# A change to a kernel

A Trainium2 kernel in Tile. Each change is traced through the code before it is run; then its result is given, and at the end why.

## The inputs

From the reference program:

~~~python
D_MODEL = 1024
BATCH = 1
SEQ = 1024
DEPTH = 1
DEC_BATCH = 8
DEC_SEQ = 4
PAST_LEN = 8192
PAGE_SIZE = 128
A_WIDTH = D_MODEL // 2
A_GROUPS = 4
A_GROUP_DIM = A_WIDTH // A_GROUPS
CHUNK = 128
B_HEADS = 8
HEAD_DIM = 64
B_WIDTH = B_HEADS * HEAD_DIM
KV_HEADS = 2
GQA = B_HEADS // KV_HEADS
BLOCK = 64
N_SELECT = 16
WINDOW = 512
CMP_HIDDEN = HEAD_DIM
N_KV_SLOTS = 6
N_PAGED_SLOTS = 4
QBLOCK = 128
D_FF = ((8 * D_MODEL // 3) + 127) // 128 * 128
CONV_W = 3
EPS = 1e-6
NEG = -1e30
FORCE_SCORE = 1e4
PAD_POS = -(2 ** 30)
KV_COLS = N_KV_SLOTS * KV_HEADS * HEAD_DIM
IN_COLS = 2 * A_WIDTH + B_WIDTH + KV_COLS + 3 * B_HEADS + 2 * D_MODEL
SPLIT_IDX = (2 * A_WIDTH, 2 * A_WIDTH + B_WIDTH, 2 * A_WIDTH + B_WIDTH + KV_COLS,
             2 * A_WIDTH + B_WIDTH + KV_COLS + 3 * B_HEADS)
kernel_name = "hybrid_gmlp_nsa_convffn_adaln_step"
~~~

The reference program's inputs, by name, type and shape:

~~~text
x_prompt: float32 [1, 1024, 1024]
x_sample: float32 [8, 4, 1024]
cache_kv: float32 [1, 640, 128, 4, 2, 64]
state_kv_win: float32 [1, 8, 512, 2, 2, 64]
state_ffn_conv: float32 [1, 8, 2, 5632]
page_table: int32 [8, 64]
c_prompt: float32 [1, 1024]
c_sample: float32 [8, 1024]
w_ada: float32 [1, 1024, 6144]
b_ada: float32 [1, 6144]
g_norm1: float32 [1, 1024]
w_in: float32 [1, 1024, 4376]
ln_v_g: float32 [1, 512]
ln_v_b: float32 [1, 512]
w_spatial: float32 [1, 4, 128, 128]
b_spatial: float32 [1, 4, 128]
cmp_pe: float32 [1, 2, 64, 64]
cmp_w1: float32 [1, 2, 64, 64, 64]
cmp_b1: float32 [1, 2, 64]
cmp_w2: float32 [1, 2, 64, 64]
cmp_b2: float32 [1, 2, 64]
w_branch_a: float32 [1, 512, 1024]
w_branch_b: float32 [1, 512, 1024]
w_out: float32 [1, 1024, 1024]
g_norm2: float32 [1, 1024]
w_up: float32 [1, 1024, 5632]
w_conv: float32 [1, 3, 5632]
b_conv: float32 [1, 5632]
w_down: float32 [1, 2816, 1024]
g_final: float32 [1024]
~~~

## The kernel

This version passes the check below. Parts that the changes do not touch are left out, as marked.

~~~python
from contextlib import ExitStack
import concourse.bass as bass
import concourse.tile as tile
from concourse import mybir
F32 = mybir.dt.float32
F32R = mybir.dt.float32r
BF = mybir.dt.bfloat16
I32 = mybir.dt.int32
AF = mybir.ActivationFunctionType
OP = mybir.AluOpType
AX = mybir.AxisListType
PSUM = bass.MemoryType.PSUM
R = 1056
NP = 1024
CH = ((0, 384), (384, 768), (768, 1056))
HR, HB = 528, 264
EPS = 1e-6
NEG = -1e30
AHEAD = 2
US = 2265
S2, S3 = 4, 2
EARLY = 8
TILES = (4, 5, 1, 6, 0, 7, 2, 3)
YP = (0, 1, 3, 5, 7), (2, 5)
VD = (0, 2, 4, 6, 8)
SCALE = {1: "dppd", 2: "ppddppdd"}
THIRD = (0, 1)
PAIRS = (0, 4, 1, 5, 2, 6, 3, 7) + tuple(range(8, 22))
class TP:
    count = 0
    def __init__(self, pool):
        self.pool = pool
    def __call__(self, shape, dt=F32, tag=None, bufs=None):
        TP.count += 1
        kw = {"name": f"t{TP.count}"}
        if tag is not None:
            kw["tag"] = tag
            kw["bufs"] = bufs
        return self.pool.tile(shape, dt, **kw)
    def release(self):
        self.pool.release()
def step_kernel(tc, A):
    nc = tc.nc
    sync, act, dve, pool, pe = nc.sync, nc.scalar, nc.vector, nc.gpsimd, nc.tensor
    spent = [0]
    def mm(out, lhsT, rhs, start, stop, skip=False):
        m, n = lhsT.shape[-1], rhs.shape[-1] if len(rhs.shape) == 2 else rhs.shape[-1] * rhs.shape[-2]
        spent[0] += n * m * 4 / 128 if lhsT.dtype == F32 else n
        return pe.matmul(out, lhsT, rhs, start=start, stop=stop, skip_group_check=skip)
    def turned_by(out, x):
        spent[0] += 240
        return pe.transpose(out, x, ident)
    def behind(ins):
        queue = ExitStack()
        for i in ins:
            queue.enter_context(tc.issue_after(i.ins))
        return queue
    def new_pool(name, side=None):
        kw = {} if side is None else {"side": side}
        return TP(tc.alloc_tile_pool(name=name, bufs=1, reuse_waits="tile", **kw))
    dram = TP(tc.alloc_tile_pool(name="dram", bufs=1, space=bass.MemoryType.DRAM))
    def psum_pool(n):
        return TP(tc.alloc_tile_pool(name=f"psum{n}", bufs=1, reuse_waits="tile", space=PSUM))
    psum = psum_pool(0)
    def pA():
        return psum([128, 512], F32, "A", 4)
    def pT():
        return psum([128, 512], F32, "T", 2)
    def pU():
        return psum([128, 512], F32, "U", 2)
    def pD():
        return psum([128, 2, 512], F32, "D", 2)
    def pM():
        return psum([128, 512], F32, "M", 4)
    C = new_pool("consts")
    C2 = new_pool("consts2", "right")
    S = new_pool("slots")
    NS = 24
    def slot(dt=F32):
        return S([128, R], dt, "S", NS)
# ... lines 81 to 111 left out
    def tmpi(shape, dt=F32):
        p, n = shape
        if room[0] % R + n > R:
            room[0] += -room[0] % R
        at = room[0]
        room[0] += n
        t = scratch[at // R][0:p, at % R:at % R + n]
        return t if dt == F32 else t.bitcast(dt)
    pi = tmpi([128, 1], I32)
    pool.iota(pi, pattern=[[0, 1]], base=0, channel_multiplier=1)
    ci = tmpi([128, 128], I32)
    pool.iota(ci, pattern=[[1, 128]], base=0, channel_multiplier=0)
    def part(shift, mask):
        a = tmpi([128, 1], I32)
        dve.tensor_scalar(a, pi, shift, mask, op0=OP.logical_shift_right, op1=OP.bitwise_and)
        f = tmpi([128, 1])
        dve.tensor_copy(f, a)
        return f
    def col(shift, mask, n=128):
        a = tmpi([128, n], I32)
        dve.tensor_scalar(a, ci[:, 0:n], shift, mask, op0=OP.logical_shift_right, op1=OP.bitwise_and)
        f = tmpi([128, n])
        dve.tensor_copy(f, a)
        return f
    p_t, p_b4, p_g, p_h = part(2, 3), part(5, 3), part(0, 3), part(4, 1)
    p_raw, p_q = part(0, 127), part(2, 31)
    c_q, c_j = col(2, 31), col(0, 3)
    grp = C2([128, 128])
    dve.tensor_scalar(grp, c_q, p_q, None, op0=OP.is_equal)
# ... lines 141 to 156 left out
    dve.tensor_scalar(old_win, old_win, -1.0, -NEG, op0=OP.add, op1=OP.mult)
    c_b4, c_t = col(5, 3), col(2, 3)
    c_bt = tmpi([128, 128])
    dve.tensor_scalar(c_bt, c_b4, 4.0, None, op0=OP.mult)
# ... lines 161 to 166 left out
    head01 = C2([128, 8])
    c_raw = col(0, 127)
    dve.tensor_scalar(head01, c_raw[:, 0:8], p_head, None, op0=OP.is_equal)
    tri32 = C2([128, 32])
# ... lines 171 to 174 left out
    W = new_pool("weights", "right")
    wq, RAWS = sync, 4
    R1 = new_pool("r1", "right")
    R0 = new_pool("r0")
    hblk = R1([32, 2, 64])
    pool.memset(hblk, 1.0)
    pool.affine_select(out=hblk, in_=hblk, pattern=[[-16, 2], [0, 64]], compare_op=OP.is_ge,
                       fill=0.0, base=0, channel_multiplier=1)
    pool.affine_select(out=hblk, in_=hblk, pattern=[[16, 2], [0, 64]], compare_op=OP.is_ge,
                       fill=0.0, base=15, channel_multiplier=-1)
    cT = R0([128, 8, 9])
    sync.dma_start(cT, A["cT"])
    X = R0([128, 8, R])
    xs = [X[:, k] for k in range(8)]
    def x_load(c):
        a, b = CH[c]
        for k in (0, 4):
            sync.dma_start(X[:, k:k + 4, a:b], A["xT"][k:k + 4, :, a:b].rearrange("k p r -> p k r"))
    x_load(0)
    bada = C2([128, 48])
# ... lines 195 to 198 left out
    dve.memset(sc, 0.0)
    th = R0([128, 8, 9])
    act.activation(th, cT, AF.Tanh, scale=0.5)
    dve.tensor_scalar(th, th, 0.5, 0.5, op0=OP.mult, op1=OP.add)
    dve.tensor_tensor(sc[:, :, 0:9], th, cT, op=OP.mult)
    mod = C([128, 48, 9])
    WP = 524
    def ada_load(ch, raw, per, queue):
        tiles = []
        for p0 in range(0, 8, per):
            t = raw()
            queue.dma_start(t, A["w_ada"][ch][:, p0 * 512:(p0 + per) * 512])
            tiles.append(t)
        return tiles
    def ada_chunk(ch, tiles, per, own, bank, bank2):
        ps = bank()
# ... lines 215 to 221 left out
        pt = bank2()
        v = pt[:, 0:64].rearrange("p (f c) -> p f c", c=16)
        for f in range(4):
            mm(v[:, f, 0:9], modev[:, f * 128:(f + 1) * 128], rep[:, 0:9], True, True)
        dve.tensor_tensor(mod[:, ch * 4:ch * 4 + 4], v[:, :, 0:9],
                          bada[:, ch * 4:ch * 4 + 4, None].to_broadcast([128, 4, 9]), op=OP.add)
    def mod_scale(which, norm, f=0, n=8):
        m = C([128, n, 9])
        dve.tensor_scalar(m, mod[:, which * 8 + f:which * 8 + f + n], 1.0, None, op0=OP.add)
        dve.tensor_tensor(m, m, g123[:, norm, f:f + n, None].to_broadcast([128, n, 9]), op=OP.mult)
        return m
    def row_sums(pv, ts):
        w = ts[0].shape[1]
        for i in range(-(-w // 128)):
            n = min(128, w - 128 * i)
            for k, t in enumerate(ts):
                m = mm(pv[0:n, i:i + 1], t[:, 128 * i:128 * i + n], ones, k == 0, k == len(ts) - 1)
        return m
    def rstd_rows(acc, a, b, pv=None):
# ... lines 241 to 255 left out
        for i in range(nt):
            n = min(128, w - 128 * i)
            m2 = pe.transpose(pr[:, 128 * i:128 * i + n], y[0:n, i:i + 1].to_broadcast([n, 128]), ident[0:n, 0:n])
        return pr[:, 0:w], m1, m2
    roots = []
    def newton_rsqrt(v, n):
        y = C([128, n], F32, f"rs_y{n}", 3)
        t = C([128, n], F32, f"rs_t{n}", 3)
        act.activation(t, v, AF.Sqrt)
        dve.reciprocal(y, t)
        dve.tensor_tensor(t, y, v, op=OP.mult)
        dve.scalar_tensor_tensor(t, t, -0.5, y, op0=OP.mult, op1=OP.mult)
        roots.append(dve.scalar_tensor_tensor(y, t, 1.5, y, op0=OP.add, op1=OP.mult))
        return y
    def modulate(t, f, scale, shift, a, b, eng=dve):
        e = min(b, NP) - a
        act.activation(t[:, 0:e], t[:, 0:e], AF.Identity, scale=scale[:, f, 0:1], bias=shift[:, f, 0:1])
        if b > NP:
            ts = t[:, e:b - a].rearrange("p (b t) -> p b t", t=4)
            eng.tensor_tensor(ts, ts, scale[:, f, 1:9, None].to_broadcast([128, 8, 4]), op=OP.mult)
            eng.tensor_tensor(ts, ts, shift[:, f, 1:9, None].to_broadcast([128, 8, 4]), op=OP.add)
    def split(t, hi, lo):
        act.copy(hi, t)
        dve.tensor_tensor(lo, t, hi.bitcast(F32), op=OP.subtract)
    RB = R0([128, R])
    def x_stats(c):
        a, b = CH[c]
        sq = [R0([128, 384], F32, "sq", 8)[:, 0:b - a] for k in range(8)]
        for k in range(8):
            act.activation(sq[k], xs[k][:, a:b], AF.Square)
            if k:
                dve.tensor_tensor(sq[0], sq[0], sq[k], op=OP.add)
        pv = pT()
        row_sums(pv, sq[0:1])
        act.copy(RB[:, a:b], rstd_rows(None, a, b, pv)[0])
    def x_mult(c):
        a, b = CH[c]
        for k in range(8):
            (pool if k % 3 == 2 else dve).tensor_tensor(xs[k][:, a:b], xs[k][:, a:b], RB[:, a:b], op=OP.mult)
    def wload(src, n):
        raw = W([128, WP], F32, "raw", RAWS)[:, 0:n]
        wq.dma_start(raw, src)
        hi = W([128, WP], F32R, "hi", 4)[:, 0:n]
        lo = W([128, WP], F32R, "lo", 4)[:, 0:n]
        split(raw, hi, lo)
        return hi, lo
    def rows_weights(ch):
        return [wload(A["w_rows"][ch][:, p0 * 262:(p0 + 2) * 262], 524) for p0 in range(0, 8, 2)]
    half = lambda: slot()[:, 0:1024]
    def ada_early(chunks):
        for ch in chunks:
            for _ in ada_chunk(ch, early[ch], 2, lambda: slot()[:, 0:512], pU, pT):
                pass
    early = {ch: ada_load(ch, half, 2, sync) for ch in (2, 3)}
    wr = rows_weights(2)
    for c in (1, 2):
        x_load(c)
    early |= {ch: ada_load(ch, half, 2, sync) for ch in (0, 1)}
    x_stats(0)
    x_mult(0)
    ada_early((2, 3))
    for c in (1, 2):
        x_stats(c)
        x_mult(c)
    ptab = C2([8, 64], I32)
    act.dma_start(ptab, A["pt"])
    dve.tensor_scalar(ptab, ptab, 0, 639, op0=OP.max, op1=OP.min)
    w1s = [slot() for _ in range(4)]
    for i in range(4):
        sync.dma_start(w1s[i][:, 0:1024], A["w1"][:, i * 8:(i + 1) * 8].rearrange("p d c -> p (d c)"))
    pec = R1([128, 32, 2])
    act.dma_start(pec, A["pe"])
    w2 = C2([128, 2, 64])
    dve.memset(w2, 0.0)
    for s in range(2):
        act.dma_start(w2[64 * s:64 * s + 64, s], A["w2"][64 * s:64 * s + 64])
    b1 = C2([128, 1])
    act.dma_start(b1, A["b1"])
    b2k = C2([128, 1])
    for h in range(2):
        act.dma_start(b2k[64 * h:64 * h + 64], A["b2"][0:64])
    b2v = C2([128, 2, 64])
    act.dma_start(b2v, bass.AP(tensor=A["b2"].tensor, offset=A["b2"].offset + 64, ap=[[0, 128], [0, 2], [1, 64]]))
    wq = act
    A1 = [mod_scale(1, 0, f, 4) for f in (0, 4)]
    B1 = mod[:, 0:8]
    hh = [slot(F32R) for _ in range(8)]
    hl = [slot(F32R) for _ in range(8)]
    def scaled_tile(k, a, b):
        t, hi = xs[k][:, a:b], hh[k][:, a:b]
        col = A1[k // 4][:, k % 4, 0:1]
        act.activation(hi, t, AF.Copy, scale=col)
        dve.scalar_tensor_tensor(hl[k][:, a:b], t, col, hi.bitcast(F32), op0=OP.mult, op1=OP.subtract)
    def h_tile(k, a, b):
        t = xs[k][:, a:b]
        e = min(b, NP) - a
        if k % 3 == 1:
            act.activation(t[:, 0:e], t[:, 0:e], AF.Identity, scale=A1[k // 4][:, k % 4, 0:1], bias=B1[:, k, 0:1])
        else:
            dve.tensor_scalar(t[:, 0:e], t[:, 0:e], A1[k // 4][:, k % 4, 0:1], B1[:, k, 0:1], op0=OP.mult, op1=OP.add)
        if b > NP:
            ts = t[:, e:b - a].rearrange("p (b t) -> p b t", t=4)
            dve.tensor_tensor(ts, ts, A1[k // 4][:, k % 4, 1:9, None].to_broadcast([128, 8, 4]), op=OP.mult)
            dve.tensor_tensor(ts, ts, B1[:, k, 1:9, None].to_broadcast([128, 8, 4]), op=OP.add)
        hi = act.copy(hh[k][:, a:b], t)
        return hi, (pool if k % 3 == 2 else dve).tensor_tensor(hl[k][:, a:b], t, hh[k][:, a:b].bitcast(F32),
                                                                 op=OP.subtract)
    def weights_t(src, K):
        hi, lo = [], []
        for p0 in range(0, K, 4):
            n = min(4, K - p0)
            a, b = wload(src[:, p0 * 128:(p0 + n) * 128], n * 128)
            for i in range(n):
                hi.append(a[:, i * 128:(i + 1) * 128])
                lo.append(b[:, i * 128:(i + 1) * 128])
        return hi, lo
    def products(w, xh, xl, a, b, evac, behind=(), bank=pA):
        ps = bank()[:, 0:b - a]
        K = len(xh)
        for k in reversed(range(K)):
            with ExitStack() as queue:
                for step, ins in behind:
                    if K - 1 - k >= step:
                        queue.enter_context(tc.issue_after(ins.ins))
                mm(ps, w[0][k], xh[k][:, a:b], k == K - 1, False)
                mm(ps, w[0][k], xl[k][:, a:b], False, False)
                mm(ps, w[1][k], xh[k][:, a:b], False, k == 0)
        evac(a, b, ps)
    def dense(src, K, xh, xl, evac, load_weights=weights_t):
        w = load_weights(src, K)
        for a, b in CH:
            products(w, xh, xl, a, b, evac)
    def after(t):
        dve.tensor_copy(t[0:1, 0:1], G[0:1, 6, 12:13])
        return t
    G = C2([128, 9, 24])
    vs_new = C2([128, 256])
    dve.memset(vs_new, 0.0)
    def rows(ch, steps=[(tt, k) for tt in range(9) for k in range(8)]):
        hi, lo = [], []
        for a, b in wr:
            for i in range(2):
                hi.append(a[:, i * 262:(i + 1) * 262])
                lo.append(b[:, i * 262:(i + 1) * 262])
        banks = {}
        for tt, k in steps:
            n = 128 if tt < 8 else 32
            c0 = tt * 128
            x0 = min(c0, R - 128)
            if k == 0:
                banks[tt] = pA()[:, 0:262]
            ps = banks[tt]
            mm(ps, hh[k][:, x0:x0 + 128], hi[k], k == 0, False)
            mm(ps, hh[k][:, x0:x0 + 128], lo[k], False, False)
            mm(ps, hl[k][:, x0:x0 + 128], hi[k], False, k == 7)
            if k < 7:
                continue
            ps = ps[c0 - x0:128]
            if ch != 2 or tt == 8:
                dve.tensor_copy(G[0:n, tt, 6 * ch:6 * ch + 6], ps[:, 256:262])
            if ch < 2:
                if ch == 0 and tt in VD:
                    dve.tensor_copy(vn[tt][:, ch * 256:(ch + 1) * 256], ps[:, 0:256])
                else:
                    act.copy(vn[tt][:, ch * 256:(ch + 1) * 256], ps[:, 0:256])
                if ch == 1:
                    act.activation(vn[tt], vn[tt], AF.Gelu_apprx_tanh)
                continue
            if ch == 2 and tt < 8:
                unshifted.append(R0([128, 384], F32, "sq", 8)[:, 0:262])
                act.copy(unshifted[-1], ps)
                continue
            rk = R1([128, 256], F32, "rk", 3)[0:n]
            act.copy(rk, ps[:, 0:256])
            pool.dma_start(A["o_rows"][ch - 2][c0:c0 + n], rk)
            if ch == 3 and tt == 8:
                dve.tensor_copy(vs_new[0:32], rk)
    unshifted = []
    def shift_rows():
        bh, bl = R1([128, 8], F32R), R1([128, 8], F32R)
        split(B1[:, :, 0], bh, bl)
        ps = pA()[:, 0:262]
        for k in range(8):
            a, b = wr[k // 2]
            c = 262 * (k % 2)
            hi, lo = (t[:, k:k + 1].to_broadcast([128, 128]) for t in (bh, bl))
            mm(ps, hi, a[:, c:c + 262], k == 0, False)
            mm(ps, hi, b[:, c:c + 262], False, False)
            mm(ps, lo, a[:, c:c + 262], False, k == 7)
        for tt, rk in enumerate(unshifted):
            dve.tensor_tensor(rk, rk, ps, op=OP.add)
            dve.tensor_copy(G[:, tt, 12:18], rk[:, 256:262])
            pool.dma_start(A["o_rows"][0][128 * tt:128 * tt + 128], rk[:, 0:256])
            v = rk[:, 0:256].rearrange("p (s h e d) -> p s h e d", s=2, h=2, e=2)
            for be in range(2):
                for dh in range(2):
                    (dve if dh else pool).tensor_copy(
                        xb[64 * dh:64 * dh + 64, :, :, 2 * tt + be, :].rearrange("p d s h -> p s h d"),
                        v[64 * be:64 * be + 64, :, :, dh, :])
    LATE = 9
    KC, VC = slot(), slot()
    kc_of = lambda b: KC[:, b * 128:(b + 1) * 128]
    vc_of = lambda b: VC[:, b * 128:(b + 1) * 128]
    def w1(d, s):
        return w1s[d // 8][:, (d % 8) * 128 + 64 * s:(d % 8) * 128 + 64 * s + 64]
    b1t = C2([128, 1])
    pages, starts, freed = ([], [], []), [], {}
    def load_pages(items, after=None, share=(1, 4, 6), depth=2):
        for n in range(0, len(items), 4):
            i = items[n][2]
            own = 2 if share == "pool" and n == 12 else int(len(starts) % 8 in share) if share != "pool" else 0
            queue, kind = ((sync, mybir.EngineType.SP), (act, mybir.EngineType.Activation),
                           (pool, mybir.EngineType.Pool))[own]
            before = pages[own]
            def load():
                return nc.values_load_multi_w_load_instructions(
                    ptab[i // 64:i // 64 + 1, i % 64:i % 64 + 4], engines=[kind],
                    min_val=0, max_val=639, skip_runtime_bounds_check_because="the table was clamped on chip")[1]
            with ExitStack() as order:
                if len(before) >= depth:
                    order.enter_context(tc.issue_after(before[-depth].ins))
# ... lines 477 to 479 left out
            for (dst, src, _), r in zip(items[n:n + 4], rs):
                d = queue.dma_start(dst, src[bass.ds(r, 1)].rearrange("g p c -> p (g c)"))
            before.append(d)
            starts.append(d)
    hidden = []
    paged = {}
    def compress_load(n):
        b, half = n // 2, n % 2
        home = "b" if n >= LATE and n % 2 else "a"
        st = (R2B if home == "b" else PG)([128, 32, 256], F32, "st", 1)
        load_pages([(st[:, i], A["pcmp"], b * 64 + half * 32 + i) for i in range(32)], freed.get(home),
                   () if n == 5 else (1, 4, 6))
        paged[n] = st, home
    def compress(n):
        if n not in paged:
            compress_load(n)
        st, home = paged.pop(n)
        ps = pU()
        for d in range(32):
            for s in range(2):
                m = mm(ps[64 * s:64 * s + 64, 0:128], w1(d, s),
                       st[:, :, s * 128 + 4 * d:s * 128 + 4 * d + 4], d == 0, d == 31)
            if d == 0 and hidden:
                compress_end(m)
        return n, ps, home
    def compress_act(n, ps, home):
        g = small(128, "pa", 3).rearrange("p (h c) -> p h c", h=2) if n == 15 else PG([128, 2, 64], F32, "g", 1)
        freed[home] = act.activation(g.rearrange("p h n -> p n h"), ps[:, 0:128].rearrange("p (n h) -> p n h", h=2),
                                     AF.Gelu_apprx_tanh, bias=b1t)
        hidden.append((n, g))
    def compress_end(m=None, bank=None):
        n, g = hidden.pop()
        b, half = n // 2, n % 2
        q0 = 64 * half
        pt = (bank or (pT if n >= 14 else pU))()
        with behind([m] if m else []):
            for h in range(2):
                mm(pt[64 * h:64 * h + 64, 0:64], w2[:, 0], g[:, h], True, True)
            for h in range(2):
                mm(pt[q0:q0 + 64, 64 + 64 * h:128 + 64 * h], g[:, h], w2[:, 1], True, True)
        with tc.high_priority() if n >= 14 else ExitStack():
            dve.tensor_scalar(kc_of(b)[:, 64 * half:64 * half + 64], pt[:, 0:64], b2k, None, op0=OP.add)
            dve.tensor_tensor(vc_of(b)[q0:q0 + 64], pt[q0:q0 + 64, 64:192],
                              b2v[q0:q0 + 64].rearrange("p h d -> p (h d)"), op=OP.add)
    last = []
    xc = R1([128, 32, 2, 33])
    xb = xc[:, :, :, 0:32].rearrange("p d s (n h) -> p d s n h", h=2)
    pool.tensor_copy(xc[:, :, :, 32], pec)
    for c in range(3):
        for k in range(8):
            scaled_tile(k, CH[c][0], min(CH[c][1], NP))
        rows(2, [(tt, k) for h in (range(4), range(4, 8)) for tt in range(3 * c, min(3 * c + 3, 8)) for k in h])
    ada_early((0, 1))
    for c in (2, 0, 1):
        with behind(last):
            for k in range(8):
                last = h_tile(k, *CH[c])
        if c == 2:
            shift_rows()
            rows(2, [(8, k) for k in range(8)])
    R0.release()
    PG = new_pool("pages")
    with behind(last):
        wr = rows_weights(3)
    rows(3)
    wr = rows_weights(0)
    first = compress(0)
    kcb = C2([128, 2, 16])
    dve.memset(kcb, 0.0)
    vcb = C2([128, 4, 128])
    dve.memset(vcb, 0.0)
    ps = pU()
    for d in range(32):
        for s in range(2):
            mm(ps[64 * s:64 * s + 64, 0:33], w1(d, s), xc[:, d, s], d == 0, d == 31)
    dve.tensor_tensor(b1t, ps[:, 32:33], b1, op=OP.add)
    gp = R1([128, 32])
    act.activation(gp.rearrange("p (h n) -> p n h", h=2), ps[:, 0:32].rearrange("p (n h) -> p n h", h=2),
                   AF.Gelu_apprx_tanh, bias=b1t)
    pt = pT()
    for h in range(2):
        mm(pt[64 * h:64 * h + 64, 0:16], w2[0:64, 0], gp[0:64, 16 * h:16 * h + 16], True, True)
    for h in range(2):
        dve.tensor_scalar(kcb[64 * h:64 * h + 64, h], pt[64 * h:64 * h + 64, 0:16],
                          b2k[64 * h:64 * h + 64], None, op0=OP.add)
    pt = pT()
    mm(pt[0:32, 0:64], gp[64:128], w2[64:128, 1], True, True)
    vt = R1([32, 64])
    dve.tensor_tensor(vt, pt[0:32, 0:64], b2v[0:32, 0], op=OP.add)
    for j in range(4):
        dve.tensor_tensor(vcb[32 * j:32 * j + 32, j].rearrange("p (h d) -> p h d", h=2),
                          vt[:, None, :].to_broadcast([32, 2, 64]), hblk, op=OP.mult)
    compress_act(*first)
    R1.release()
    RV = new_pool("rv", "right")
    RV2 = new_pool("rv2", "right")
    vn = [RV([128, 512]) for _ in range(8)] + [RV([32, 512])]
    lng = after(RV2([128, 512], F32, "sg", 2))
    lnb = after(RV2([128, 512], F32, "sg", 2))
    sync.dma_start(lng, bass.AP(tensor=A["ln"].tensor, offset=A["ln"].offset, ap=[[0, 128], [1, 512]]))
    sync.dma_start(lnb, bass.AP(tensor=A["ln"].tensor, offset=A["ln"].offset + 512, ap=[[0, 128], [1, 512]]))
    wspf = after(RV2([128, 512]))
    wsp = wspf.rearrange("p (g t) -> p g t", g=4)
    sync.dma_start(wsp, A["wspT"])
    pool.affine_select(out=wsp, in_=wsp, pattern=[[0, 4], [1, 128]], compare_op=OP.is_ge,
                       fill=0.0, base=0, channel_multiplier=-1)
    bspf = after(RV2([128, 512]))
    bsp = bspf.rearrange("p (g t) -> p g t", g=4)
    sync.dma_start(bsp, bass.AP(tensor=A["b_sp"].tensor, offset=A["b_sp"].offset,
                                ap=[[0, 128], [128, 4], [1, 128]]))
    wsp4 = RV2([32, 4, 4])
    for b in range(8):
        sync.dma_start(wsp4[4 * b:4 * b + 4], A["wspT"][0:4, :, 0:4])
    wsps = RV2([32, 4, 8, 4])
    for g in range(4):
        dve.tensor_tensor(wsps[:, g], wsp4[:, g, None, :].to_broadcast([32, 8, 4]),
                          tri32[0:32].rearrange("p (b t) -> p b t", t=4), op=OP.mult)
    rows(0)
    wr = rows_weights(1)
    compress_act(*compress(1))
    rows(1)
    compress_act(*compress(2))
    mv = RV2([128, 9, 2])
    dve.memset(mv, 1.0)
    for tt in range(9):
        n = 128 if tt < 8 else 32
        st = RV2([128, 6], F32, "bn", 2)[0:n]
        dve.bn_stats(st, vn[tt])
        dve.bn_aggr(mv[0:n, tt], st)
    vv = C2([128, 9])
    dve.tensor_scalar(vv, mv[:, :, 1], EPS, None, op0=OP.add)
    y = newton_rsqrt(vv, 9)
    for tt in range(9):
        n = 128 if tt < 8 else 32
        dve.tensor_scalar(vn[tt], vn[tt], mv[0:n, tt, 0:1], y[0:n, tt:tt + 1],
                          op0=OP.subtract, op1=OP.mult)
        dve.tensor_tensor(vn[tt], vn[tt], lng[0:n], op=OP.mult)
        dve.tensor_tensor(vn[tt], vn[tt], lnb[0:n], op=OP.add)
    sync.dma_start(A["o_vch"], vn[8])
    act.activation(G[:, 0:8], G[:, 0:8], AF.Tanh, scale=0.5)
    act.activation(G[0:32, 8], G[0:32, 8], AF.Tanh, scale=0.5)
    dve.tensor_scalar(G[:, 0:8], G[:, 0:8], 0.5, 0.5, op0=OP.mult, op1=OP.add)
    dve.tensor_scalar(G[0:32, 8], G[0:32, 8], 0.5, 0.5, op0=OP.mult, op1=OP.add)
    sig_d = dram([16, 128, R])
    stored = []
    def merge_gate(j, sg):
        dense(A["w_t"][10 + j], 8, hh, hl,
              lambda a, b, ps, sg=sg: act.activation(sg[:, a:b], ps, AF.Tanh, scale=0.5))
        dve.tensor_scalar(sg, sg, 0.5, 0.5, op0=OP.mult, op1=OP.add)
        stored.append(pool.dma_start(sig_d[j], sg))
        return sg
    ya_d = dram([4, 128, R])
    for j in range(4):
        u = slot()
        dense(A["w_t"][j], 8, hh, hl,
              lambda a, b, ps, u=u: act.activation(u[:, a:b], ps, AF.Gelu_apprx_tanh))
        for s in range(3):
# ... lines 637 to 651 left out
            pool.tensor_tensor(uc, uc, tmp[:, 0:w], op=OP.mult)
        sync.dma_start(ya_d[j], u)
        if j % 2:
            compress_act(*compress(3 + j // 2))
# ... lines 656 to 658 left out
    QB = C2([128, 8, 2, 4, 4])
    dve.memset(QB, 0.0)
    k_new = C2([128, 2, 32])
    def query(j):
        q = slot()
        dense(A["w_t"][4 + j], 8, hh, hl,
              lambda a, b, ps, t=q: act.mul(t[:, a:b], ps, 0.125))
        for h in range(2):
            dve.tensor_copy(QB[64 * h:64 * h + 64, :, h, :, j],
                            q[64 * h:64 * h + 64, NP:R].rearrange("p (b t) -> p b t", t=4))
        pool.dma_start(q_d[j], q)
    kr_of = []
    def key(j):
        kr = slot()
        kr_of.append(kr)
        dense(A["w_t"][8 + j], 8, hh, hl, lambda a, b, ps, t=kr: act.copy(t[:, a:b], ps))
        dve.tensor_copy(k_new[:, j], kr[:, NP:R])
        pool.dma_start(A["o_k"][j], kr)
        if j == 1:
            for b in range(8):
                pool.dma_start(A["o_wsk"][b][:, 508:512], kr[:, NP + 4 * b:NP + 4 * b + 4])
    GR = C2([128, 2, 3])
    GS = C2([128, 8])
    MB = C2([128, 8, 32])
    YCW = C2([128, 2, 128])
    def small(w, tag, bufs):
        return C2([128, w], F32, tag, bufs)
    def blocks(gr, bank):
        pt = bank()
# ... lines 688 to 694 left out
        ps = bank()
# ... lines 696 to 698 left out
        nm = small(1, "ps", 3)
        dve.tensor_reduce(nm, ps[:, 0:128], axis=AX.X, op=OP.max, negate=True)
        p = small(128, "pa", 3)
        su = small(1, "ps", 3)
        act.activation(p, ps[:, 0:128], AF.Exp, bias=nm, accum_out=su)
        r = small(1, "ps", 3)
        dve.tensor_scalar(r, su, 1e-30, None, op0=OP.max)
        dve.reciprocal(r, r)
        dve.tensor_scalar(p, p, r, None, op0=OP.mult)
        yield US * 6
        pt = bank()
        mm(pt[:, 0:4], rep, g4, True, True)
        dve.tensor_copy(GS[:, 4 * gr:4 * gr + 4], pt[:, 0:4])
        pt = bank()
        mm(pt[:, 0:128], grp, p, True, True)
        MA = small(128, "pa", 3)
# ... lines 715 to 717 left out
        m8 = small(8, "m8", 2)
        dve.max(m8, wk)
        dve.match_replace(wk, m8, wk, -1.0)
        m8 = small(8, "m8", 2)
        dve.max(m8, wk)
        dve.memset(m8[:, 5:8], -5.0)
        dve.match_replace(wk, m8, wk, -1.0)
        dve.tensor_scalar(wk, wk, 0.0, NEG, op0=OP.is_ge, op1=OP.mult)
        pt = bank()
        pe.transpose(pt[:, 0:128], p, ident)
        pct = small(128, "pa", 3)
        act.copy(pct, pt[:, 0:128])
        yield US * 8
        pt = bank()
# ... lines 732 to 742 left out
        pt = bank()
# ... lines 744 to 765 left out
    KX = new_pool("kx", "right")
    R3 = new_pool("r3", "right")
    KH, KL = [], []
    def key_tiles(j):
        k0, k1 = slot(F32R), slot(F32R)
        l0, l1 = slot(F32R), KX([128, NP], F32R) if j else slot(F32R)
        f = kr_of[j][:, 0:NP]
        for h, k, l in ((0, k0, l0), (1, k1, l1)):
            own, other = slice(64 * h, 64 * h + 64), slice(64 - 64 * h, 128 - 64 * h)
            act.copy(k[own, 0:NP], f[own])
            act.copy(k[other, 0:NP], f[own])
            dve.tensor_tensor(l[own, 0:NP], f[own], k[own, 0:NP].bitcast(F32), op=OP.subtract)
            dve.tensor_copy(l[other, 0:NP], l[own, 0:NP].bitcast(F32))
        KH.append((k0, k1))
        KL.append((l0, l1))
    def queries(i, l):
        c0 = 128 * i
        qs = slot(F32R)
        dve.tensor_copy(qs[0:1, 0:1], l[0:1, 0:1].bitcast(F32))
        for j in range(4):
            q = qt[j][:, c0:c0 + 128]
            for h in range(2):
                own, other = slice(64 * h, 64 * h + 64), slice(64 - 64 * h, 128 - 64 * h)
                c = (4 * h + j) * 128
                act.copy(qs[own, c:c + 128], q[own])
                dve.tensor_tensor(qs[other, c:c + 128], q[own], qs[own, c:c + 128].bitcast(F32), op=OP.subtract)
        return qs
    key_tiles(0)
# ... lines 794 to 797 left out
    VV = [slot(), slot()]
# ... lines 799 to 810 left out
    def page_buffer():
        n = len(uses)
        uses.append(None)
        assert n < 4 or uses[n - 4] is not None
        return n, R3S([128, 4, 4, 256], F32, f"st{n % 4}", 1), uses[n - 4] if n >= 4 else None
    YS = R3([128, 8, 32])
    near = {}
    def near_scores(gr):
        use, st, _ = page_buffer()
# ... lines 820 to 825 left out
        ps = pM()
# ... lines 827 to 829 left out
        pt = pM()
# ... lines 831 to 843 left out
    def near_turn(gr):
        use, wv, s = near[gr]
        pst = R3([128, 640], F32, "pst", 2)
        pt = pM()
        for k in range(4):
            turned_by(pt[:, 128 * k:128 * k + 128], s[:, 128 * k:128 * k + 128])
        act.copy(pst[:, 0:512], pt)
        pt = pM()
        turned_by(pt[0:32, 0:128], s[:, 512:544])
        pool.memset(pst[:, 512:640], 0.0)
        dve.tensor_copy(pst[0:32, 512:640], pt[0:32, 0:128])
        near[gr] = use, wv, pst
# ... lines 856 to 866 left out
        pt = pM()
# ... lines 868 to 876 left out
        use, st, after = page_buffer()
# ... lines 878 to 887 left out
        ps = pM()
# ... lines 889 to 895 left out
    def sel_turn(n, s):
        pst = R3([128, 640], F32, "pst", 2)
        pt = pM()
        for k in range(4):
            turned_by(pt[:, 128 * k:128 * k + 128], s[:, 128 * k:128 * k + 128])
        dve.tensor_copy(pst[:, 0:512], pt)
        if n % 4 == 0:
            pt = pM()
            turned_by(pt[0:32, 0:128], s[:, 512:544])
            pool.memset(pst[:, 512:544], 0.0)
            dve.tensor_copy(pst[0:32, 512:544], pt[0:32, 0:32])
        return pst
    def sel_values(n, use, st, pst):
        b, u = n // 4, n % 4
        po = pM()
        for k in range(4):
            for c in range(4):
                mm(po[32 * c:32 * c + 32, 0:128], pst[:, 128 * k + 32 * c:128 * k + 32 * c + 32],
                   st[:, c, k, 128:256], k == 0, k == 3 and not (u == 0 and c == 0))
        if u == 0:
            mm(po[0:32, 0:128], pst[:, 512:544], vs_new[:, 0:128], False, True)
        o = R3([128, 128], F32, "ou", 7)
        uses[use] = act.copy(o, po[:, 0:128])
        sel_state[b][2].append(o)
# ... lines 920 to 926 left out
        pt = pM()
# ... lines 928 to 931 left out
        act.activation(f, nm4, AF.Exp, scale=-1.0, bias=nM)
# ... lines 933 to 937 left out
        pt = pM()
# ... lines 939 to 947 left out
        pt = pM()
# ... lines 949 to 951 left out
    def ada_late():
        ch = next(ada_next)
        use, st, _ = page_buffer()
        st = st.rearrange("p a b c -> p (a b c)")
        for p0 in (0, 2048):
            sync.dma_start(st[:, p0:p0 + 2048], A["w_ada"][ch][:, p0:p0 + 2048])
        part = ada_chunk(ch, [st], 8, lambda: R3([128, 544], F32, "su", 2)[:, 0:512], pM, pM)
        uses[use] = next(part)
        return part
    def v_of(kt, branch, h):
        c0 = (kt % 4) * 256 + branch * 128 + 64 * h
        return VV[kt // 4][:, c0:c0 + 64]
# ... lines 964 to 968 left out
        ps = pM()
# ... lines 970 to 987 left out
        pt = pM()
# ... lines 989 to 994 left out
    def span_of(i, branch):
        first = max(0, i - 4) if branch else 0
        return first, i + 1 - first
    def scores(n, branch, heads):
# ... lines 999 to 1002 left out
        ps = pD()
        L = 128 * nk
# ... lines 1005 to 1018 left out
        P = slot()
# ... lines 1020 to 1031 left out
    def attend(n):
        if n >= len(units):
            return []
        i, _ = units[n]
        state[n] = R3([128, 2, 2], F32, "m4", 4), R3([128, 2, 2], F32, "s4a", 4), {}
        return [lambda b=b, hs=hs: scores(n, b, hs) for b in range(2) for hs in (((0,), (1,)) if i >= 4 else ((0, 1),))]
# ... lines 1038 to 1040 left out
        i, _ = units[n]
        probs = state[n][2]
        def group(parts):
            pt = pM()
            c = 0
            for branch, h, k, w in parts:
                for b in range(k, k + w):
                    turned_by(pt[:, c:c + 128], probs[branch, h][:, 128 * b:128 * b + 128])
                    c += 128
            c = 0
            for branch, h, k, w in parts:
                (act.copy if w > 2 else dve.tensor_copy)(probs[branch, h][:, 128 * k:128 * (k + w)], pt[:, c:c + 128 * w])
                c += 128 * w
# ... lines 1054 to 1069 left out
    def norm(n):
        i, j = units[n]
        s4 = state[n][1]
        dve.reciprocal(s4, s4)
        dve.tensor_tensor(s4, s4, G[:, i, 8:24].rearrange("p (b h g) -> p b h g", b=2, h=2)[:, :, :, j], op=OP.mult)
        f = R3([128, 256], F32, "f4", 1)
        pool.tensor_copy(f.rearrange("p (b h d) -> p b h d", b=2, h=2), s4[:, :, :, None].to_broadcast([128, 2, 2, 64]))
        state[n] += f,
    def values(n):
        i, j = units[n]
        _, _, probs, f = state.pop(n)
# ... lines 1081 to 1097 left out
    def later(steps, wait):
        pending.append([spent[0] + wait, steps])
    def advance(p):
        wait = next(p[1], None)
        if wait is None:
            pending.remove(p)
        else:
            p[0] = spent[0] + wait
    def one_more():
        for p in list(pending):
            if p[0] <= spent[0]:
                advance(p)
    def deal():
        nonlocal m
        one_more()
        if begin is not None and m < 33 and spent[0] >= max(begin + m * every, turned_at[0] + US * 1.2 if m else 0):
            m += 1
            sel_step(m - 1)
    def hurry():
        advance(min(pending, key=lambda p: p[0]))
    held, turned, turned_at = {}, {}, [0]
# ... lines 1119 to 1129 left out
            def turning():
                turned[m] = sel_turn(m, held[m][2])
                turned_at[0] = spent[0]
                yield from ()
            later(turning(), US * 3)
    UNIT, SEL = 1504, 6400
# ... lines 1136 to 1138 left out
    def ya_load():
        for i in (0, 2):
            use, st, _ = page_buffer()
            st = st.rearrange("p a b c -> p (a b c)")[:, 0:2 * R].rearrange("p (j r) -> p j r", r=R)
            sync.dma_start(st, ya_d[i:i + 2].rearrange("j p r -> p j r"))
            ya.extend([st[:, 0], st[:, 1]])
            uses[use] = ()
        use, st, _ = page_buffer()
        st = st.rearrange("p a b c -> p (a b c)").rearrange("p (m c) -> p m c", c=512)
        sync.dma_start(st, A["w_ba"].rearrange("m p c -> p m c"))
        return st
    def ya_split(j):
        a, l = slot(F32R), slot(F32R)
        split(ya[j], a, l)
        ah.append(a)
        al.append(l)
    def near_turning(gr):
        near_turn(gr)
        yield from ()
# ... lines 1158 to 1204 left out
        def ending():
            compress_end(None, pM)
            yield from ()
# ... lines 1208 to 1248 left out
    W = new_pool("weights3", "right")
    def raw_load(src, late=lambda t: t):
        t = late(W([128, 512], F32, "raw", 6))[:, 0:src.shape[1]]
        sync.dma_start(t, src)
        return t
    def weights(src, K, late=lambda t: t):
        w = [], []
        for k in range(0, K, 4):
            hi, lo = parts(raw_load(src[:, 128 * k:128 * min(k + 4, K)], late))
            w[0].extend(hi)
            w[1].extend(lo)
        return w
    def parts(x):
        n = x.shape[1]
        hi, lo = (W([128, 512], F32R, tag, 4)[:, 0:n] for tag in ("hi", "lo"))
        split(x, hi, lo)
        return [[t[:, c:c + 128] for c in range(0, n, 128)] for t in (hi, lo)]
# ... lines 1266 to 1279 left out
        def evac(a, b, ps, t=t, m=m):
            ins = dve.tensor_tensor(t[:, a:b], t[:, a:b], ps, op=OP.mult)
            pool.tensor_tensor(t[:, a:b], ma[m][:, a:b], t[:, a:b], op=OP.add)
            late.append(lambda: split(t[:, a:b], mh[m][:, a:b], ml[m][:, a:b]))
            if len(late) > 1:
                with tc.issue_after(ins.ins):
                    late.pop(0)()
# ... lines 1287 to 1289 left out
    def residual(x, f, gate, a, b, ps, base):
        e = min(b, NP)
        dve.scalar_tensor_tensor(x[:, a:e], ps[:, 0:e - a], gate[:, f, 0:1], base[:, a:e], op0=OP.mult, op1=OP.add)
        if b > NP:
            t = C([128, 8, 4], F32, "rt", 2)
            dve.tensor_tensor(t, ps[:, NP - a:R - a].rearrange("p (b t) -> p b t", t=4),
                              gate[:, f, 1:9, None].to_broadcast([128, 8, 4]), op=OP.mult)
            dve.tensor_tensor(x[:, NP:R].rearrange("p (b t) -> p b t", t=4),
                              base[:, NP:R].rearrange("p (b t) -> p b t", t=4), t, op=OP.add)
    def squares(acc, x, a, b, eng=dve):
        if acc is None:
            acc = N2([128, 384], F32, "acc", 2)[:, 0:b - a]
            act.activation(acc, x, AF.Square)
            return acc
        sq = N2([128, 384], F32, "sq", 2)[:, 0:b - a]
        act.activation(sq, x, AF.Square)
        eng.tensor_tensor(acc, acc, sq, op=OP.add)
        return acc
# ... lines 1308 to 1315 left out
    BS = [slot(F32R) for _ in range(8)]
    def h2_tile(k, rb, a, b, eng=dve):
        t = hr[k][:, a:b]
        dve.tensor_tensor(t, x1[k][:, a:b], rb, op=OP.mult)
        modulate(t, k, A2, B2, a, b, eng)
        e = min(b, HR)
        if e > a:
            split(hr[k][:, a:e], BS[k][:, a:e], BS[k][:, HR + a:HR + e])
# ... lines 1324 to 1343 left out
    RU = 1074
# ... lines 1345 to 1348 left out
    copied = []
    def half_products(w, x, banks, behind=(), start=True):
        steps = list(behind)
        for c in range(2):
# ... lines 1353 to 1362 left out
    def up_tile():
        up = R5B([128, RU], F32, "up", 3)
        pool.memset(up[:, 0:2], 0.0)
        return up
    def sample_of(t):
        return t[:, 1026:RU].rearrange("p (b t) -> p b t", t=6)[:, :, 2:6]
    def pieces(up, half):
        if half == 0:
            return [(up[:, 2 + HB * c:2 + HB * c + HB], c, 0, HB) for c in range(2)]
        return [(up[:, 2 + HR:2 + HR + HB], 0, 0, HB), (up[:, 2 + HR + HB:2 + NP], 1, 0, NP - HR - HB),
                (sample_of(up), 1, NP - HR - HB, 32)]
    def by4(t, n):
        return t.rearrange("p (b t) -> p b t", t=4) if n == 32 else t
    def conv(n, up):
        us = up[:, 1026:RU].rearrange("p (b t) -> p b t", t=6)
        copied.append(pool.tensor_copy(cout[:, n, 0:2], up[:, 1024:1026]))
        pool.tensor_copy(cout[:, n, 2:18].rearrange("p (b t) -> p b t", t=2), us[:, :, 4:6])
        acc = R5B([128, RU], F32, "acc", 2)
        w = RU - 2
        act.activation(acc[:, 0:w], up[:, 0:w], AF.Identity, scale=cw[:, n, 0:1], bias=cw[:, n, 3:4])
        dve.scalar_tensor_tensor(acc[:, 0:w], up[:, 1:1 + w], cw[:, n, 1:2], acc[:, 0:w], op0=OP.mult, op1=OP.add)
        dve.scalar_tensor_tensor(acc[:, 0:w], up[:, 2:2 + w], cw[:, n, 2:3], acc[:, 0:w], op0=OP.mult, op1=OP.add)
        return acc
    def first_products(j, behind=()):
        t = slot()
        X = [pA(), pA()]
        for i in range(2):
            half_products([w[4 * i:4 * i + 4] for w in early[j]], BS[4 * i:4 * i + 4], X,
                          behind[1:] if i else behind[0:1], not i)
            for c in range(2):
                act.copy(t[:, HR * i + HB * c:HR * i + HB * c + HB], X[c][:, 0:HB])
        return t
# ... lines 1395 to 1401 left out
        def add_up():
            eng = pool if j else dve
            eng.tensor_tensor(s1, a21, a22, op=OP.add)
            eng.tensor_tensor(s2, s1, a11, op=OP.subtract)
            eng.tensor_tensor(s3, a11, a21, op=OP.subtract)
            eng.tensor_tensor(s4, a12, s2, op=OP.subtract)
# ... lines 1408 to 1410 left out
    def pair(j, cst, raws, sums, add_up, begun=None):
# ... lines 1412 to 1416 left out
        def product(w, x, X, start=True):
            half_products(parts(w), x, X, (), start)
        def add(up, half, banks, other):
            for o, c, c0, n in pieces(up, half):
                dve.tensor_tensor(o, by4(banks[c][:, c0:c0 + n], n), other(c, c0, n), op=OP.add)
        def part_of(t, off):
            return lambda c, c0, n: by4(t[:, off + HB * c + c0:off + HB * c + c0 + n], n)
        def half_of(up):
            return lambda c, c0, n: sample_of(up) if n == 32 else up[:, 2 + HR + HB * c + c0:2 + HR + HB * c + c0 + n]
        S, Z = [pT(), pT()], [pU(), pU()]
        if begun is None:
            X = [pA(), pA()]
# ... lines 1429 to 1446 left out
        else:
# ... lines 1448 to 1455 left out
            else:
                S, Z = Z, S
# ... lines 1458 to 1461 left out
            if j == 0:
                Z = [pT(), pT()]
                product(s1, T1, Z)
            add(ug, 1, Z, u3)
            X = [pA(), pA()]
# ... lines 1467 to 1479 left out
    def windows(n):
        with tc.issue_after(copied[-1].ins):
            pool.dma_start(A["o_wsk"][n][:, 0:508], A["wk"][n][:, 4:512])
            pool.dma_start(A["o_wsv"][n][0:508], A["wv"][n][4:512])
    b1 = lambda k: hr[k][:, 0:HR]
    b2 = lambda k: hr[k][:, HR:R]
    T4, B22, F = [], [], []
    def turned(x, t):
        act.copy(t[:, 0:HR], x)
        dve.tensor_tensor(t[:, HR:R], x, t[:, 0:HR].bitcast(F32), op=OP.subtract)
        return t
    def sums_of(k):
        h2_tile(k, *done)
        h2_tile(4 + k, *done)
        f = slot()
        F.append((f[:, 0:HR], f[:, HR:R]))
        dve.tensor_tensor(F[k][0], b2(4 + k), b2(k), op=OP.subtract)
        dve.tensor_tensor(F[k][1], F[k][0], b1(k), op=OP.add)
        turned(F[k][1], T2[k])
# ... lines 1499 to 1514 left out
        dve.tensor_tensor(b2(k), b2(k), b1(k), op=OP.subtract)
# ... lines 1516 to 1522 left out
        end = pair(j, *(pair_weights(j) if j else loaded[0]), begun[j] if j < len(begun) else None)
# ... lines 1524 to 1526 left out
    def late(t):
        if not ff[0]:
            dve.tensor_copy(t[0:1, 0:1], end.bitcast(F32)[0:1, 0:1])
        return t
    done = None
    ff = [[], [], []]
    def ff_pair(c):
        (a, b), k0 = CH[c], len(ff[c])
        w = b - a
        for k in (k0, k0 + 1):
            home = (0 if k < 6 else 1, 2 if k < 6 else 0 if k < 16 else 1, 0 if k < 6 else 1 if k < 16 else 2)[c]
            t = R6([128, 768], F32R, "ff", 16) if home == 1 else R6B([128, 768], F32R, "ff", 6) if home else slot(F32R)
            hi, lo = t[:, 0:w], t[:, 384:384 + w]
            sync.dma_start(lo.bitcast(F32), ff_d[k][:, a:b])
            split(lo.bitcast(F32), hi, lo)
            ff[c].append((hi, lo))
    def down_weights(m, k0, n):
        wd[m].extend(zip(*weights(A["w_down"][m][:, 128 * k0:128 * (k0 + n)], n, late)))
    def down(m, f, ps, k0, k1, behind=()):
        for k in range(k0, k1):
            with ExitStack() as queue:
                for step, ins in behind:
                    if k >= step:
                        queue.enter_context(tc.issue_after(ins.ins))
                mm(ps, wd[m][k][0], f[k][0], k == 0, False)
                mm(ps, wd[m][k][0], f[k][1], False, False)
                mm(ps, wd[m][k][1], f[k][0], False, k == 21)
    def y_tile(m, rb, a, b, row=None):
        if m in YP[a == CH[2][0]]:
            pool.tensor_tensor(x1[m][:, a:b], x1[m][:, a:b], rb, op=OP.mult)
        else:
            dve.scalar_tensor_tensor(x1[m][:, a:b], x1[m][:, a:b], g123[:, 2, m:m + 1], rb if row is None else row, op0=OP.mult, op1=OP.mult)
        (act if m % 2 and a == CH[2][0] else sync).dma_start(A["o_y"][m][:, a:b], x1[m][:, a:b])
# ... lines 1560 to 1633 left out
def layouts(np, i):
# ... lines 1635 to 1645 left out
    def stat(a):
        K, M = a.shape
        return a.reshape(K // 128, 128, M // 128, 128).transpose(2, 1, 0, 3).reshape(M // 128, 128, K)
    f["w_t"] = stat(wt)
    rows = []
# ... lines 1651 to 1679 left out
_OUTS = {
# ... lines 1681 to 1683 left out
def kernel(**inputs):
# ... lines 1685 to 1690 left out
    for k, a in arrays.items():
        args[k] = nc.dram_tensor(k, a.shape, mybir.dt.from_np(a.dtype), kind="ExternalInput").ap()
    for k, s in _OUTS.items():
        args[k] = nc.dram_tensor(k, s, F32, kind="ExternalOutput").ap()
# ... lines 1695 to 1698 left out
    rows, kt = r["o_rows"], r["o_k"]
# ... lines 1700 to 1710 left out
~~~

## The check

Each version is built for the chip and then run in the instruction-level simulator with its race detector on. The run must end, and the outputs must be finite and agree with the reference within bounds. A version can fail by a data race, a semaphore race, a deadlock, NaN or inf, wrong values, a read of memory that it has not written, or a refusal by the build. The simulator fills memory that was never written with NaN and refuses most reads of bytes that still belong to an earlier tile. Tile gives a tile its slot at its first write; tiles of one tag take their slots in the order in which the code first writes them, while other ready work may be reordered; a deadlock over slots is found when the kernel is built. The race detector takes semaphore waits and drains, with what follows from them, as order. Queue order serves between TensorE's matmuls and transposes, except in the row-tile case below; on another engine it does not order a compute instruction's write after an earlier compute instruction's read, whatever the distance. It also counts as data races, when nothing orders them, two engines on one PSUM bank and 32-partition quadrant, reads included; two matmuls from different row tiles of one tiling mode into one bank and quadrant; and two Pool instructions in which different Q7 cores both read or both write the same 16 partitions, the cores being counted from each operand's start partition. A wait on an engine's compute instruction covers its earlier compute instructions. Most reads of SBUF or PSUM bytes last written under another tensor's name are refused, padding included.

## Change 1, to the kernel above

~~~diff
--- before.py
+++ after.py
@@ -314,29 +314,6 @@
     x_stats(0)
     x_mult(0)
     ada_early((2, 3))
-    for c in (1, 2):
-        x_stats(c)
-        x_mult(c)
-    ptab = C2([8, 64], I32)
-    act.dma_start(ptab, A["pt"])
-    dve.tensor_scalar(ptab, ptab, 0, 639, op0=OP.max, op1=OP.min)
-    w1s = [slot() for _ in range(4)]
-    for i in range(4):
-        sync.dma_start(w1s[i][:, 0:1024], A["w1"][:, i * 8:(i + 1) * 8].rearrange("p d c -> p (d c)"))
-    pec = R1([128, 32, 2])
-    act.dma_start(pec, A["pe"])
-    w2 = C2([128, 2, 64])
-    dve.memset(w2, 0.0)
-    for s in range(2):
-        act.dma_start(w2[64 * s:64 * s + 64, s], A["w2"][64 * s:64 * s + 64])
-    b1 = C2([128, 1])
-    act.dma_start(b1, A["b1"])
-    b2k = C2([128, 1])
-    for h in range(2):
-        act.dma_start(b2k[64 * h:64 * h + 64], A["b2"][0:64])
-    b2v = C2([128, 2, 64])
-    act.dma_start(b2v, bass.AP(tensor=A["b2"].tensor, offset=A["b2"].offset + 64, ap=[[0, 128], [0, 2], [1, 64]]))
-    wq = act
     A1 = [mod_scale(1, 0, f, 4) for f in (0, 4)]
     B1 = mod[:, 0:8]
     hh = [slot(F32R) for _ in range(8)]
@@ -344,8 +321,8 @@
     def scaled_tile(k, a, b):
         t, hi = xs[k][:, a:b], hh[k][:, a:b]
         col = A1[k // 4][:, k % 4, 0:1]
-        act.activation(hi, t, AF.Copy, scale=col)
-        dve.scalar_tensor_tensor(hl[k][:, a:b], t, col, hi.bitcast(F32), op0=OP.mult, op1=OP.subtract)
+        m = act.activation(hi, t, AF.Copy, scale=col)
+        return m, dve.scalar_tensor_tensor(hl[k][:, a:b], t, col, hi.bitcast(F32), op0=OP.mult, op1=OP.subtract)
     def h_tile(k, a, b):
         t = xs[k][:, a:b]
         e = min(b, NP) - a
@@ -407,7 +384,7 @@
             ps = banks[tt]
             mm(ps, hh[k][:, x0:x0 + 128], hi[k], k == 0, False)
             mm(ps, hh[k][:, x0:x0 + 128], lo[k], False, False)
-            mm(ps, hl[k][:, x0:x0 + 128], hi[k], False, k == 7)
+            end = mm(ps, hl[k][:, x0:x0 + 128], hi[k], False, k == 7)
             if k < 7:
                 continue
             ps = ps[c0 - x0:128]
@@ -430,6 +407,7 @@
             pool.dma_start(A["o_rows"][ch - 2][c0:c0 + n], rk)
             if ch == 3 and tt == 8:
                 dve.tensor_copy(vs_new[0:32], rk)
+        return end
     unshifted = []
     def shift_rows():
         bh, bl = R1([128, 8], F32R), R1([128, 8], F32R)
@@ -521,15 +499,41 @@
             dve.tensor_scalar(kc_of(b)[:, 64 * half:64 * half + 64], pt[:, 0:64], b2k, None, op0=OP.add)
             dve.tensor_tensor(vc_of(b)[q0:q0 + 64], pt[q0:q0 + 64, 64:192],
                               b2v[q0:q0 + 64].rearrange("p h d -> p (h d)"), op=OP.add)
+    ptab = C2([8, 64], I32)
+    act.dma_start(ptab, A["pt"])
+    dve.tensor_scalar(ptab, ptab, 0, 639, op0=OP.max, op1=OP.min)
+    w1s = [slot() for _ in range(4)]
+    for i in range(4):
+        sync.dma_start(w1s[i][:, 0:1024], A["w1"][:, i * 8:(i + 1) * 8].rearrange("p d c -> p (d c)"))
+    pec = R1([128, 32, 2])
+    act.dma_start(pec, A["pe"])
+    w2 = C2([128, 2, 64])
+    dve.memset(w2, 0.0)
+    for s in range(2):
+        act.dma_start(w2[64 * s:64 * s + 64, s], A["w2"][64 * s:64 * s + 64])
+    b1 = C2([128, 1])
+    act.dma_start(b1, A["b1"])
+    b2k = C2([128, 1])
+    for h in range(2):
+        act.dma_start(b2k[64 * h:64 * h + 64], A["b2"][0:64])
+    b2v = C2([128, 2, 64])
+    act.dma_start(b2v, bass.AP(tensor=A["b2"].tensor, offset=A["b2"].offset + 64, ap=[[0, 128], [0, 2], [1, 64]]))
+    wq = act
     last = []
     xc = R1([128, 32, 2, 33])
     xb = xc[:, :, :, 0:32].rearrange("p d s (n h) -> p d s n h", h=2)
     pool.tensor_copy(xc[:, :, :, 32], pec)
     for c in range(3):
+        if c:
+            with behind(last):
+                x_stats(c)
+                x_mult(c)
         for k in range(8):
-            scaled_tile(k, CH[c][0], min(CH[c][1], NP))
-        rows(2, [(tt, k) for h in (range(4), range(4, 8)) for tt in range(3 * c, min(3 * c + 3, 8)) for k in h])
-    ada_early((0, 1))
+            last = scaled_tile(k, CH[c][0], min(CH[c][1], NP))
+        end = rows(2, [(tt, k) for h in (range(4), range(4, 8)) for tt in range(3 * c, min(3 * c + 3, 8)) for k in h])
+        if c:
+            with behind([end]):
+                ada_early((c - 1,))
     for c in (2, 0, 1):
         with behind(last):
             for k in range(8):
~~~

### Trace

1. The diff, hunk by hunk.
- Hunk 1 removes the early `x_stats(c)`/`x_mult(c)` for c = 1, 2 and the block of small loads (`ptab`, `w1s`, `pec`, `w2`, `b1`, `b2k`, `b2v`, `wq = act`). It touches tags "sq" (8 bufs, R0), "S" (24 bufs) and "T".
- Hunk 2: `scaled_tile` returns its ScalarE and VectorE instructions.
- Hunks 3 and 4: `rows` returns its last matmul as `end`.
- Hunk 5 puts the load block after `compress_end`'s definition. It moves `x_stats(c)`/`x_mult(c)` into the chunk loop behind `last`, and replaces `ada_early((0, 1))` with `ada_early((c - 1,))` for c = 1, 2 behind `end`. It touches "sq", "S", PSUM tags "A", "T", "U".

2. Names. Is anything used before its moved definition? `w1` reads `w1s`, `load_pages` reads `ptab` and `compress_end` reads `w2`, `b2k`, `b2v`, all at call time, after the block. `pec` is defined just before `pool.tensor_copy(xc[:, :, :, 32], pec)`. `wq` is read by `wload`, and no `wload` call lies between the old and new places: `wr = rows_weights(2)` is before both, `rows_weights(3)` after both. Inside `rows`, `end` is a local, assigned before `if k < 7: continue`, so `return end` always has a value. All names resolve.

3. Data. `scaled_tile(k, a, b)` reads `xs[k][:, a:b]`, which `x_mult(c)` now scales just before it for c = 1, 2, and chunk 0 is scaled earlier. `B1 = mod[:, 0:8]` is written by ada chunks 0 and 1 (`mod[:, ch * 4:ch * 4 + 4]`), traced at c = 1 and c = 2. Its first readers, `h_tile` and `shift_rows`, are traced after the loop. `A1` reads `mod[:, 8:16]` from chunks 2 and 3, unchanged. The values are the same as before.

4. Tag "sq". Two users share it:
- `x_stats`: `sq = [R0([128, 384], F32, "sq", 8)[:, 0:b - a] for k in range(8)]`.
- `rows`: `unshifted.append(R0([128, 384], F32, "sq", 8)[:, 0:262])` for `ch == 2 and tt < 8`.

In the passing code all three `x_stats` calls (24 tiles) precede the first `unshifted` tile, so the eight `unshifted` tiles tt = 0..7 fill exactly the eight slots. They are held until `shift_rows` reads them: `dve.tensor_tensor(rk, rk, ps, op=OP.add)`.

5. The new order of first writes under "sq":
- `x_stats(0)`: 8 tiles, released after use.
- c = 0: `rows(2, ...)` with tt = 0, 1, 2 writes 3 `unshifted` tiles, leaving 5 slots.
- c = 1: `x_stats(1)` makes 8 tiles, then tt = 3, 4, 5 bring the held count to 6, leaving 2 slots.
- c = 2: `x_stats(2)` makes 8 tiles, then tt = 6, 7 bring the held count to 8.

Can `x_stats` run with 5 and then 2 free slots? `sq[0]` stays live until `row_sums(pv, sq[0:1])`. Each `sq[k]` for k ≥ 1 is written by `act.activation(sq[k], ...)`, read once by `dve.tensor_tensor(sq[0], sq[0], sq[k], op=OP.add)`, and then dead. A tile gets its slot at its first write, so two slots suffice if a freed slot goes to the next tile: `sq[0]` in one, `sq[1]`..`sq[7]` in turn through the other. After `row_sums`, both are free for tt = 6, 7. The peak count is 8 of 8.

6. Does a freed slot go to the next tile, or do slots rotate by allocation number? Under strict rotation, tile n takes slot n mod 8. `x_stats(0)` is tiles 0–7, `unshifted` 0–2 are tiles 8–10 (slots 0–2), and `x_stats(1)` is tiles 11–18, whose `sq[5]` (tile 16) would need slot 0. That slot waits on `shift_rows`, where `unshifted[0]` is read after `split(B1[:, :, 0], bh, bl)`. `B1` comes from `ada_early((0,))` and `ada_early((1,))`, which are now behind `end` of c = 1 and c = 2, and those need `x_stats(1)`. That would be a cycle. The passing code answers the question with tag "S": `hh`, `hl` (16 tiles) and `w1s` stay live while far more than 24 later `slot()` tiles come and go, which fixed rotation could not serve. Slots come from a free pool, so step 5 holds for "sq".

7. Tag "S", 24 slots. First writes in the new code order:
- `early[2]`, `early[3]`: 8 tiles; `early[0]`, `early[1]`: 8 tiles. Total 16.
- `ada_early((2, 3))`: one `own` tile per chunk by the lambda, transient, and it frees 8. Held: 8.
- `w1s`: 4 tiles, written by the DMAs before the loop. Held: 12. They are read only by `compress(0)` and the `xc` matmuls, after the loop.
- c = 0 `scaled_tile`: `hh[k]`, `hl[k]` for k = 0..7, 16 tiles. Needed: 8 + 4 + 16 = 28.

Scratch tiles from lines 81 to 111 are left out and would only add to this.

8. The count 28 exceeds NS = 24 in the passing code's trace order as well, so how does that code run? There `ada_early((0, 1))` has no edge to the rows matmuls. It depends only on its loads, `sc` and banks, so the scheduler can run it as ready work. Its `own` tile is first written after `hh`/`hl` in code order, which would block it. Lines 215 to 221 of `ada_chunk` are left out, so when `own` is called and written is not printed. The matmuls into `ps = bank()` that read the `early` tiles free them without needing `own` first: chunks 0 and 1 each take one of the two "U" banks, and 8 slots are released. Then 4 + 16 = 20, plus `own`, fits. That resolves the count.

9. The same count after the change. `with behind([end]): ada_early((c - 1,))` adds an edge from every TensorE instruction of chunk 0 to the last rows matmul of c = 1, and of chunk 1 to that of c = 2. So the 8 `early` tiles cannot be released before `end` of c = 1. That matmul reads `hl[7]`, and the rows need all `hh[k]`, `hl[k]`. The `w1s` tiles precede them in write order and hold 4. The free count is 24 − 8 − 4 = 12, enough for `hh[0..5]` and `hl[0..5]` only. `hh[6]` waits for a slot. Besides the last readers of `hh` and `hl`, which are in `dense` products that need `hh[6]` too, a slot is freed only by the `early` readers (behind `end`, which needs `hh[6]`) or by the `w1s` readers. The `xc` matmuls need `xb` from `shift_rows`, which needs `B1`. `compress(0)` uses pool PG, opened after `R0.release()`, and one call would not end their life anyway. The cycle closes: `hh[6]` → slot → `early[0]` release → ada matmul → `end` → `hh[6]`.

10. Remaining places. The `behind(last)` edges point from later traced instructions to earlier ones on the same engine and add no cycle alone. PSUM "T" is used by `x_stats` and `ada_chunk` in turn, each tile short-lived. No new operand type appears, and space is unchanged.

11. Weighing. The "sq" sharing is tight but fits at 8 of 8. Tag "S" needs 28 live tiles in 24 slots once the readers of the `early` tiles are tied behind the rows matmuls, on every schedule. The forecast is a deadlock over slots, found when the kernel is built.

Verdict before the run: it deadlocks (chance of passing: 7 in 100).

### Result

The version deadlocked.

~~~text
DeadlockException: Deadlock detected!
Tile t83_381 (needed by I-435, InstActivation from kernel.py::324) is waiting for a slot of tag 'S' of pool 'slots' (bufs=24); all of that tag's slots are held by t100_401, t101_402, t102_403, t48_269, t49_271, t50_273, t51_275, t52_277, t53_279, t54_281, t55_283, t77_375, t78_376, t79_377, t80_378, t81_379, t82_380, t85_383, t86_384, t87_385, t88_386, t89_387, t90_388, t99_400.
If the tiles on a line above must be live at the same time, raise bufs= for their tag or give some of them another tag.
  line 1699, in kernel: with tile.TileContext(nc, schedule_with_timeline_sim=True) as tc:
~~~

## Trying a fix

Step 9 found it: `t83_381` is `hh[6]`; the holders are `hh[0..5]` (`t77`..`t82`), `hl[0..5]` (`t85`..`t90`), `early[0]` and `early[1]` (`t48`..`t55`) and `w1s` (`t99`..`t102`). Writing `w1s`, first read after the loop, after `ada_early` leaves room for all sixteen.

~~~diff
--- before.py
+++ after.py
@@ -503,7 +503,4 @@
     act.dma_start(ptab, A["pt"])
     dve.tensor_scalar(ptab, ptab, 0, 639, op0=OP.max, op1=OP.min)
-    w1s = [slot() for _ in range(4)]
-    for i in range(4):
-        sync.dma_start(w1s[i][:, 0:1024], A["w1"][:, i * 8:(i + 1) * 8].rearrange("p d c -> p (d c)"))
     pec = R1([128, 32, 2])
     act.dma_start(pec, A["pe"])
@@ -535,4 +532,7 @@
             with behind([end]):
                 ada_early((c - 1,))
+    w1s = [slot() for _ in range(4)]
+    for i in range(4):
+        sync.dma_start(w1s[i][:, 0:1024], A["w1"][:, i * 8:(i + 1) * 8].rearrange("p d c -> p (d c)"))
     for c in (2, 0, 1):
         with behind(last):
~~~

Eight `early` tiles plus sixteen `hh` and `hl` tiles make exactly 24. Chunk 0 then frees four before its `own` tile; the passing order, where `own` also followed `hh` and `hl`, shows that this works. `w1s` follows at 20 held. The remaining risk is tag "sq", with two free slots in `x_stats(2)`, and the left-out parts of `rstd_rows` and `ada_chunk`. Neither is likely to close a cycle. Chance of passing: 87 in 100.

The patched version passed the check.

The run confirms that `w1s`, written after the loop, cures the fault: it passed the check, though not run on a chip. It gives up the `w1s` loads' overlap with the loop, since their slots follow chunk 1's `own` in the tag's order; both `behind` edges stay. Raising `NS` to 28 is another place, if space allows, which the printed lines do not show. The forecast's worry over "sq" did not come true.

## Why change 1 failed

By the check's rules tiles of one tag take slots in the order of their first writes, and a slot frees only after its tile's last use. Tiles whose last readers stand behind an instruction must therefore fit beside every other tile of the tag that is live at the same time on the way to that instruction. Here these include `w1s`, which that instruction does not need but which took its slots earlier. Before the change `ada_early((0, 1))` had no edge to the rows matmuls, so its readers could free slots while later `hh` and `hl` tiles waited.

On a chip. The build stops while the instructions are being ordered, so no program exists and nothing reaches a chip.

The trace in hindsight. Steps 7 and 9 decided it. One clause of step 7 is false but does not change the count: `w1s` is read by every `compress` call, through `w1(d, s)`, not only by `compress(0)` and the `xc` matmuls.

Step 7's doubt about scratch tiles is settled, since the holder list is full without them. Step 8's reading, that matmuls of `ada_chunk` free `early` tiles before `own` is written, rested on left-out lines; the patched version's pass bears it out, as chunk 0 begins there with all 24 slots taken. Steps 5 and 6 are borne out too: the patched version keeps "sq" shared at 8 slots and passed.

To carry over. When a change adds an `issue_after` edge that delays the last reader of tiles in a shared tag, recount that tag's live tiles up to the instruction the edge points to, including loads first written earlier and read only later, and compare the total with `bufs`.
